# A change to a kernel

A Trainium2 kernel in raw Bass. Each change is traced through the code before it is run; then its result is given, and at the end why.

## The inputs

From the reference program:

~~~python
D_MODEL = 2048
BATCH = 1
SEQ = 256
DEPTH = 1
CHUNK = 64
D_MIX = D_MODEL
D_CONV = D_MIX // 2
D_MLSTM = D_MIX - D_CONV
CONV_K = 3
M_HEADS = 8
M_HEAD_DIM = D_MLSTM // M_HEADS
D_IN = 3 * D_CONV + 4 * D_MLSTM + 2 * M_HEADS
PEER_HEADS = 8
N_KEYS = 128
N_EXPERTS = N_KEYS * N_KEYS
PEER_TOPK = 16
PEER_QDIM = 256
PEER_HALF = PEER_QDIM // 2
PEER_BLOCK = 128
ALPHA = (2 * DEPTH) ** 0.25
BETA = (8 * DEPTH) ** -0.25
LN_EPS = 1e-5
Q_BLOCK = 128
D_MIX_2 = D_MODEL
HGRN_WIDTH = D_MIX_2 // 2
HGRN_DK = 128
HGRN_HEADS = HGRN_WIDTH // HGRN_DK
HGRN_DV = HGRN_WIDTH // HGRN_HEADS
FOX_WIDTH = D_MIX_2 - HGRN_WIDTH
FOX_HEAD_DIM = 128
FOX_HEADS = FOX_WIDTH // FOX_HEAD_DIM
D_FF = ((8 * D_MODEL // 3 + 255) // 256) * 256
CONV_WIDTH = 3
EPS = 1e-6
FOX_GATE_BIAS_OFFSET = 2.0
IN_SIZES = (HGRN_HEADS * HGRN_DK, HGRN_HEADS * HGRN_DK, HGRN_WIDTH, HGRN_WIDTH,
            FOX_WIDTH, FOX_WIDTH, FOX_WIDTH, FOX_HEADS)
D_IN_2 = sum(IN_SIZES)
def setup_inputs(seed=0):
    out = dict(first_inputs(seed))
    for name, value in second_inputs(seed + 1).items():
        if name != "x":
            out[name + "_2"] = value
    return out
def setup_inputs(seed=0):
    import zlib
    import numpy as np
    out = dict(_drawn_inputs(seed))
    spreads = {}
    factors = {'ln_in_b': 2.806,
     'conv_b': 8.0,
     'mh_norm_g': 4.107,
     'ln1_b': 3.117,
     'ln2_b': 3.267,
     'norm1_gain_2': 2.834,
     'hgrn_norm_gain_2': 7.79,
     'fox_gate_bias_2': 3.011,
     'norm2_gain_2': 11.127,
     'ffn_conv_b_2': 31.701,
     'final_norm_gain_2': 21.442}
    for name, (base, spread) in spreads.items():
        noise = np.random.default_rng([zlib.crc32(name.encode()), seed]).standard_normal(out[name].shape)
        drawn = base * np.exp(spread * noise) if base else spread * noise
        out[name] = __import__('jax').numpy.asarray(drawn.astype(out[name].dtype))
    for name, factor in factors.items():
        out[name] = (out[name] * factor).astype(out[name].dtype)
    return out
~~~

## The kernel

This version passes the check below. Parts that the changes do not touch are left out, as marked.

~~~python
from contextlib import ExitStack
import concourse.bass as bass
from concourse import mybir
F32 = mybir.dt.float32
F32R = mybir.dt.float32r
I32 = mybir.dt.int32
U32 = mybir.dt.uint32
ALU = mybir.AluOpType
ACT = mybir.ActivationFunctionType
AX = mybir.AxisListType.X
ds = bass.ds
P = 128
T = 256
TB = T // P
D = 2048
DC = D // P
W = 512
UC = 4
UNITS = DC // UC
H = 8
# ... lines 21 to 26 left out
FPAIRS = FF // W
NEXP = 16384
NKEY = 128
TOPK = 16
ALPHA = 2.0 ** 0.25
LN_EPS = 1e-5
RMS_EPS = 1e-6
LOWEST = -3.0e38
# ... lines 35 to 40 stand in the diff
def wait_alone(eng, sem, value, passed):
    eng.wait_ge(sem, value).then_inc(passed, 1)
class Chain:
    def __init__(self, eng, sem, passed):
        self.eng, self.sem, self.passed, self.n, self.reg, self.per = eng, sem, passed, 0, None, 0
    def __call__(self, instruction, *signals):
        self.n += 1
        instruction.then_inc(self.sem, 1)
        value = self.n if self.reg is None else self.reg * self.per + self.n
        for s in signals:
            self.eng.wait_ge(self.sem, value).then_inc(s, 1)
        if not signals and self.reg is None:
            self.eng.wait_ge(self.sem, value)
        elif not signals:
            wait_alone(self.eng, self.sem, value, self.passed)
    def enter(self, reg, first, per):
        self.reg, self.per, self.at = reg, per, self.n
        self.n -= first * per
    def leave(self, first, trips):
        made = self.n + first * self.per - self.at
        assert made == self.per, f"the loop's body makes {made} links"
        self.n = self.at + trips * self.per
        self.reg = None
# ... lines 64 to 67 left out
def build(nc, inp, out, ctx):
    def sem(name):
        return ctx.enter_context(nc.semaphore(name))
    class S:
        x_in = sem("x_in")
        norm_in = sem("norm_in")
# ... lines 74 to 82 left out
        pool_passed = sem("pool_passed")
# ... lines 84 to 89 left out
        tm_ready = sem("tm_ready")
        xt_ps = sem("xt_ps")
        xt_hi = sem("xt_hi")
        xt_lo = sem("xt_lo")
# ... lines 94 to 124 left out
        scores_cp = sem("scores_cp")
# ... lines 126 to 128 left out
        dot_done = sem("dot_done")
        dots_ready = sem("dots_ready")
        gelu_ready = sem("gelu_ready")
        ew_ready = sem("ew_ready")
        diag_ready = sem("diag_ready")
# ... lines 134 to 141 stand in the diff
        f_ready = sem("f_ready")
        lnf_ready = sem("lnf_ready")
        b_ready = sem("b_ready")
# ... lines 145 to 175 left out
        final = sem("final")
# ... lines 177 to 180 left out
    def at(name, kb, shape, dt=F32):
        return nc.alloc_sbuf_tensor_at(name, [P, *shape], dt, offset=base + int(kb * K))
# ... lines 183 to 185 left out
    XH = at("XH", 64, [DC, T], F32R)
    XL = at("XL", 80, [DC, T], F32R)
    RES = at("RES", 96, [TB, D])
    MIX = at("MIX", 112, [DC, T])
    GAIN = at("GAIN", 112, [D])
    BIAS = at("BIAS", 120, [D])
    ident = at("ident", 128, [P])
# ... lines 193 to 201 left out
    SM = 137.25
# ... lines 203 to 205 left out
    mv = at("mv", SM + 0.75, [TB, 2])
    rstd = at("rstd", SM + 0.8125, [TB])
    msq = at("msq", SM + 0.84375, [TB])
# ... lines 209 to 218 left out
    PH = 139
# ... lines 220 to 238 left out
    HS = PH + 66.5
# ... lines 240 to 244 left out
    hr = at("hr", HS + 0.625, [H])
    nmax = at("nmax", HS + 0.75, [2, TB])
    psum_ = at("psum_", HS + 0.8125, [2, TB])
    stats = at("stats", HS + 0.875, [TB, 4, 6])
# ... lines 249 to 268 left out
    KE = at("KE", PH + 54.5, [NCH - 1, DH])
    E2 = at("E2", PH + 24, [2, 384])
    PM2 = at("PM2", PH + 27, [2, 384])
# ... lines 272 to 278 stand in the diff
    best = at("best", TK + 2, [2, TOPK])
    bidx = at("bidx", TK + 2.125, [2, TOPK], U32)
# ... lines 281 to 293 left out
    vidx = at("vidx", TK + 3.375, [2, TOPK], U32)
    dots = at("dots", TK + 3.5, [2, TOPK])
    acts = at("acts", TK + 3.625, [2, TOPK])
    ew = at("ew", TK + 3.75, [2, TOPK])
# ... lines 298 to 307 stand in the diff
    al = [at(f"al{k}", PH + 50 + k, [T], F32R) for k in range(2)]
    PS = ctx.enter_context(nc.psum_tensor("PS", [P, 8, 512], F32))
    raw_full = [sem(f"raw_full{k}") for k in range(UNITS)]
    hi_full = [sem(f"hi_full{k}") for k in range(2)]
    lo_full = [sem(f"lo_full{k}") for k in range(2)]
    w_free = [sem(f"w_free{k}") for k in range(2)]
# ... lines 314 to 319 stand in the diff
        if not (isinstance(s, int) and s == 0):
            sp.wait_ge(lo_full[u % 2], (s - 1) * 2 + u // 2 + 1)
        sp.dma_start(raw[u][:], src).then_inc(raw_full[u], 16)
    def split_hi(act, s, u):
        act.wait_ge(raw_full[u], (s + 1) * 16)
        if not (isinstance(s, int) and s == 0 and u < 2):
            act.wait_ge(w_free[u % 2], s * 2 + u // 2)
        act.copy(wh[u % 2][:], raw[u][:]).then_inc(hi_full[u % 2], 1)
    def split_lo(dve, s, u):
        dve.wait_ge(hi_full[u % 2], s * 2 + u // 2 + 1)
        dve.tensor_tensor(wl[u % 2][:], raw[u][:], wh[u % 2][:].bitcast(F32),
                          ALU.subtract).then_inc(lo_full[u % 2], 1)
    def slab_ready(eng, s):
        eng.wait_ge(w_free[1], s * 2 + 2)
    def lead(eng, split, s0):
        split(eng, s0, 0)
        split(eng, s0, 1)
# ... lines 337 to 356 left out
    def pe_slab(pe, half, buf, cm, events=None, slab=None, x_in=None):
        if not (isinstance(half, int) and half == 0):
            pe.wait_ge(evac[buf], half)
        for u in range(UNITS):
# ... lines 361 to 363 left out
            mm_unit(pe, u, buf, cm).then_inc(w_free[u % 2], 1)
            for f in (events or {}).get((slab, u), ()):
                f()
    def mm_unit(pe, u, buf, cm):
        k = u % 2
        if cm:
            o = cm_out(buf)
            for t in range(4):
                for c in range(UC):
                    x = slice(t * P, t * P + P)
                    d = u * UC + c
                    first = u == 0 and c == 0 and t % 2 == 0
                    pe.matmul(o[:, t, :], wh[k][:, c, x], XH[:, d, :], start=first, stop=False,
                              skip_group_check=True)
                    pe.matmul(o[:, t, :], wh[k][:, c, x], XL[:, d, :], start=False, stop=False,
                              skip_group_check=True)
                    m = pe.matmul(o[:, t, :], wl[k][:, c, x], XH[:, d, :], start=False,
                                  stop=d == DC - 1, skip_group_check=True)
            return m
        o = tm_out(buf)
        for tb in range(TB):
            y = slice(tb * P, tb * P + P)
            for c in range(UC):
                d = u * UC + c
                pe.matmul(o[:, tb, :], XH[:, d, y], wh[k][:, c, :], start=d == 0, stop=False,
                          skip_group_check=True)
                pe.matmul(o[:, tb, :], XH[:, d, y], wl[k][:, c, :], start=False, stop=False,
                          skip_group_check=True)
                m = pe.matmul(o[:, tb, :], XL[:, d, y], wh[k][:, c, :], start=False,
                              stop=d == DC - 1, skip_group_check=True)
# ... lines 394 to 418 stand in the diff
    def mix_lo(dve, n, g):
        dve.wait_ge(S.mix_hi, 4 * n + g + 1)
        dve.tensor_tensor(XL[:, 4 * g:4 * g + 4, :], MIX[:, 4 * g:4 * g + 4, :],
                          XH[:, 4 * g:4 * g + 4, :].bitcast(F32), ALU.subtract).then_inc(S.mix_lo, 1)
# ... lines 423 to 426 left out
    def _(sp):
        def row(v, n):
            return v.partition_broadcast(P)
        for tb in range(TB):
            sp.dma_start(RES[:, tb, :], inp["x"][0].rearrange("(b p) d -> b p d", p=P)[tb]).then_inc(S.x_in, 16)
        sp.dma_start(GAIN[:], row(inp["ln_in_g"], D)).then_inc(S.norm_in, 16)
        sp.dma_start(BIAS[:], row(inp["ln_in_b"], D)).then_inc(S.norm_in, 16)
        sp.wait_ge(S.stage_clear, 1)
        sp.dma_start(stage[0:24, 0, :], inp["conv_w"][0].rearrange("j (c p) -> (j c) p", p=P)).then_inc(S.stage_in, 16)
        sp.dma_start(stage[24:32, 0, :], inp["conv_b"][0].rearrange("(c p) -> c p", p=P)).then_inc(S.stage_in, 16)
        sp.dma_start(stage[32:48, 0, :], inp["hgrn_lb_param_2"].rearrange("l (c p) -> (l c) p", p=P)).then_inc(S.stage_in, 16)
# ... lines 438 to 441 left out
        sp.dma_start(stage[FC:2 * FC, 2, :], inp["ffn_conv_b_2"][0].rearrange("(c p) -> c p", p=P)).then_inc(S.stage_in, 16)
        sp.dma_start(bgate[:], row(inp["b_gate"][0], 16)).then_inc(S.small_in, 16)
        sp.dma_start(fbias[:], row(inp["fox_gate_bias_2"][0], H)).then_inc(S.small_in, 16)
        sp.dma_start(hgain[:], row(inp["hgrn_norm_gain_2"][0], DH)).then_inc(S.small_in, 16)
        sp.dma_start(mhg[:], row(inp["mh_norm_g"][0], HW)).then_inc(S.small_in, 16)
        w_in = w_view(inp["w_in"])
        sp.dma_start(wg_raw[:], w_in[:, :, 14 * W:14 * W + 16]).then_inc(S.small_in, 16)
        def stream(s0, w, c0, n):
            if s0 == 0:
                for u in range(UNITS):
                    load_unit(sp, 0, u, w[:, u * UC:(u + 1) * UC, c0:c0 + W])
                s0, c0, n = 1, c0 + W, n - 1
            with sp.Fori(0, n) as i:
                for u in range(UNITS):
                    load_unit(sp, i + s0, u, w[:, u * UC:(u + 1) * UC, ds(i * W + c0, W)])
        stream(0, w_in, 6 * W, 6)
        stream(6, w_in, 2 * W, 4)
        stream(10, w_in, 0, 2)
        stream(12, w_in, 12 * W, 2)
        stream(S_OUT, w_view(inp["w_out"]), 0, 2)
        sp.wait_ge(S.mix_lo, 4)
        sp.dma_start(GAIN[:], row(inp["ln1_g"][0], D)).then_inc(S.norm_in, 16)
        sp.dma_start(BIAS[:], row(inp["ln1_b"][0], D)).then_inc(S.norm_in, 16)
        keys = inp["peer_keys"][0].rearrange("h q n c -> (h q) n c")
        for n in range(2 * H):
            sp.dma_start(KR[:, n, :], keys[n]).then_inc(S.keys_in, 16)
        stream(S_OUT + 2, w_view(inp["w_out"]), 2 * W, 2)
        stream(S_WQ, w_view(inp["peer_wq"]), 0, 4)
# ... lines 470 to 481 stand in the diff
        stream(S_IN2 + 2, w_in2, 0, 2)
        stream(S_IN2 + 4, w_in2, 4 * W, 2)
        stream(S_IN2 + 6, w_in2, 8 * W, 6)
        stream(S_IN2 + 12, w_in2, 6 * W, 2)
        w_out2 = w_view(inp["w_out_2"])
        def load_out(j):
            for u in range(UNITS):
                r = (u + UNITS // 2) % UNITS * UC
                load_unit(sp, S_OUT2 + j, u, w_out2[:, r:r + UC, j * W:(j + 1) * W])
# ... lines 491 to 493 left out
        sp.dma_start(GAIN[:], row(inp["norm2_gain_2"][0], D)).then_inc(S.norm_in, 16)
        load_out(2)
        load_out(3)
        wgt, wup = w_view(inp["w_ffn_gate_2"]), w_view(inp["w_ffn_up_2"])
        with sp.Fori(0, FPAIRS) as i:
# ... lines 499 to 505 left out
        sp.wait_ge(S.tm_ready, 8)
        sp.dma_start(GAIN[:], row(inp["final_norm_gain_2"], D)).then_inc(S.norm_in, 16)
        for tb in range(TB):
            sp.wait_ge(S.final, tb + 1)
            sp.dma_start(out[0].rearrange("(b p) d -> b p d", p=P)[tb], RES[:, tb, :]).then_inc(S.stored, 16)
        sp.wait_ge(S.stored, 16 * TB)
    @block.gpsimd
    def _(pool):
        link = Chain(pool, S.pool_chain, S.pool_passed)
# ... lines 515 to 532 left out
        def gather(buf, idx, k, table, sem):
            pool.indirect_dma_start(buf[:], None, table, bass.IndirectOffsetOnAxis(ap=idx[:, k:k + 1], axis=0),
                                    ).then_inc(sem, 16)
        def u_row(s, tb, k, first):
            if not (first and k < RING):
                wait_alone(pool, S.dot_done, s * TOPK + k - RING + 1, S.pool_passed)
            gather(ub[k % RING], uidx[:, tb, :], k, inp["peer_u"][0], u_full[k % RING])
        def v_row(s, tb, k, first):
            if first and k == 0:
                pool.wait_ge(w_free[1], 2 * S_WQ + 8)
            if not (first and k < RING):
                wait_alone(pool, S.v_done, s * TOPK + k - RING + 1, S.pool_passed)
            gather(vb[k % RING], vidx[:, tb, :], k, inp["peer_v"][0], v_full[k % RING])
        def step(s, tb, first=False):
            wait_alone(pool, S.uidx_ready, s + 1, S.pool_passed)
            for k in range(TOPK):
                u_row(s, tb, k, first)
                if not first:
                    v_row(s - 1, 1 - tb, k, isinstance(s, int) and s == 1)
        step(0, 0, True)
        step(1, 1)
        with pool.Fori(1, H) as i:
# ... lines 555 to 561 stand in the diff
        def root(n, x):
            act.wait_ge(S.square_ready, n + 1)
            act.activation(x, x, ACT.Sqrt).then_inc(S.root_ready, 1)
        root(0, rstd[:])
        act.wait_ge(S.small_in, 80)
        act.copy(wg_h[:], wg_raw[:]).then_inc(S.wg_hi, 1)
        lead(act, split_hi, S_IN)
        x_hi(act, 0)
        def q_out(dst, scale):
            def f(s):
                slab_ready(act, s)
                act.activation(dst[:, 4 * (s % 2):4 * (s % 2) + 4, :], cm_out(s % 2), ACT.Copy,
                               scale=scale).then_inc(evac[s % 2], 1)
            return f
        def v_out(s):
            slab_ready(act, s)
            act.copy(VX[:, :, 4 * (s % 2):4 * (s % 2) + 4, 0:DH],
# ... lines 579 to 635 left out
        x_hi(act, 1)
        def pq_out(s):
            slab_ready(act, s)
            j = s - S_WQ
            act.copy(PQ[:, 4 * j:4 * j + 4, :], cm_out(s % 2)).then_inc(evac[s % 2], 1)
        def scores_out(q):
            for tb in range(TB):
                n = TB * q + tb
                act.wait_ge(S.score_ps, n + 1)
                act.copy(SC[:, tb, 2 * q:2 * q + 2, :, :],
                         PS[:, 4 + n % 4, :].rearrange("p (h c k) -> p h c k", h=2, c=2)).then_inc(S.scores_cp, 1)
        def soft(n, par):
            act.wait_ge(S.soft_arg, n + 1)
            act.activation(eexp[:], tops[:], ACT.Exp, bias=nmx[:, 0:1], accum_out=esum[:]).then_inc(S.soft_exp, 1)
        act.wait_ge(S.tm_ready, 4)
        run_slabs(act, split_hi, S_WQ, 4, plan(
            each(pq_out, S_WQ, 4),
# ... lines 653 to 663 stand in the diff
        soft(1, 1)
# ... lines 665 to 678 stand in the diff
        def part(x, j):
            return x[:, 4 * j:4 * j + 4, :]
        def f_out(s):
# ... lines 682 to 693 left out
        def gq_out(s):
            slab_ready(act, s)
            j = s % 2
            act.activation(part(G_Q, j), cm_out(j), ACT.Copy, scale=SCALE).then_inc(evac[j], 1)
            act.wait_ge(S.ke_arg, j + 1)
            act.activation(part(G_E, j), part(G_E, j), ACT.Exp).then_inc(S.expe_ready, 1)
        def nb_exp(j):
            act.wait_ge(S.q_decayed, j + 1)
            act.activation(part(G_K, j), part(G_B, j), ACT.Exp, scale=-1.0).then_inc(S.expnb_ready, 1)
        def fqk_out(dst, scale):
            def f(s):
                slab_ready(act, s)
                act.wait_ge(S.k_decayed, 2)
                act.activation(part(dst, s % 2), cm_out(s % 2), ACT.Copy, scale=scale).then_inc(evac[s % 2], 1)
            return f
        def tm_copy(dst):
            def f(s):
                slab_ready(act, s)
                act.copy(dst[:, :, W * (s % 2):W * (s % 2) + W], tm_out(s % 2)).then_inc(evac[s % 2], 1)
# ... lines 713 to 722 left out
        def g_step(n):
            if n < H:
# ... lines 725 to 729 left out
                act.copy(KE[CHUNK:P, 1, :], kt[CHUNK:P, 0, :]).then_inc(S.g_ke, 1)
            if n >= 2:
                act.wait_ge(S.g_o, n - 1)
                act.copy(GO[:, n - 2, :, :], PS[:, 7, 0:T].rearrange("p (b d) -> p b d", b=TB)).then_inc(S.g_ocp, 1)
        def a_step(n):
            if 2 <= n < H + 2:
# ... lines 736 to 739 left out
                act.copy(PM2[:, g % 2, :], PS[:, 5, 0:384]).then_inc(S.a_pTcp, 1)
# ... lines 741 to 749 left out
        run_slabs(act, split_hi, S_IN2, 14, plan(
            [(j, 3, lambda j=j: outs2[j](S_IN2 + j)) for j in range(13)],
            [(0, 1, wf_split), (*slot(GATES2), a_gates)],
            [(1 + j, 0, lambda j=j: f_log(j)) for j in range(2)],
# ... lines 754 to 760 stand in the diff
        slab_ready(act, S_OUT2 - 1)
        act.wait_ge(S.mix_a, H)
        mix_hi(act, 0)
        split_hi(act, S_OUT2, 1)
# ... lines 765 to 767 left out
        mix_hi(act, 2)
        turned_out(S.g_turn, 1)
        act.wait_ge(S.mix_y, 4)
# ... lines 771 to 777 stand in the diff
            if not (isinstance(n, int) and n == 0):
                act.wait_ge(S.ff_up, n)
            for t in range(4):
                w2 = cols[:, 2, ds(n * 4 + t, 1)] if not isinstance(n, int) else cols[:, 2, 4 * n + t:4 * n + t + 1]
                b = cols[:, 2, ds(n * 4 + t + FC, 1)] if not isinstance(n, int) else cols[:, 2, FC + 4 * n + t:FC + 4 * n + t + 1]
                a = act.activation(FY[:, t, :], cm_out(0)[:, t, :], ACT.Identity, bias=b, scale=w2)
# ... lines 784 to 787 left out
        def ff_pair(n, s, first=False):
            for u in range(2 if first else 0, UNITS):
                split_hi(act, s, u)
            split_hi(act, s + 1, 0)
            split_hi(act, s + 1, 1)
            gate_conv(n, s)
            split_hi(act, s + 1, 2)
            gate_silu(n)
            split_hi(act, s + 1, 3)
        ff_pair(0, S_FF, True)
        with act.Fori(1, FPAIRS) as i:
            ff_pair(i, i * 2 + S_FF)
        act.wait_ge(S.ff_up, FPAIRS)
        def down_hi(j, s):
            for u in range(UNITS):
                split_hi(act, s, u)
                act.copy(ah[u % 2][:], FA[:, ds(j * UNITS + u, 1), :].rearrange("p o n -> p (o n)")
                         if not isinstance(j, int) else FA[:, j * UNITS + u, :]).then_inc(S.ah_full, 1)
# ... lines 806 to 812 stand in the diff
        def inverse_root(n, x, src, eps):
            dve.tensor_scalar(x, src, eps, None, ALU.add).then_inc(S.square_ready, 1)
            dve.wait_ge(S.root_ready, n + 1)
            link(dve.reciprocal(x, x))
        def row_stats(tb, q):
            return dve.bn_stats(stats[:, tb, q, :], RES[:, tb, q * W:(q + 1) * W])
        def moments():
# ... lines 820 to 826 stand in the diff
            for tb in range(TB):
                link(dve.scalar_tensor_tensor(RES[:, tb, :], RES[:, tb, :], mv[:, tb, 0:1], GAIN[:],
# ... lines 829 to 840 stand in the diff
            link(dve.tensor_tensor(msq[:], msq[:], mv[:, :, 1], ALU.add))
            inverse_root(n, rstd[:], msq[:], RMS_EPS)
            dve.wait_ge(S.norm_in, norms_in)
            for tb in range(TB):
                dve.scalar_tensor_tensor(dst[:, tb, :], RES[:, tb, :], rstd[:, tb:tb + 1], GAIN[:],
                                         ALU.mult, ALU.mult).then_inc(ready, 1)
        def x_lead(n, s0):
            split_lo(dve, s0, 0)
            x_lo(dve, n, 0, 5)
            split_lo(dve, s0, 1)
            x_lo(dve, n, 5, 8)
        for tb in range(TB):
            dve.wait_ge(S.x_in, 32)
            for q in range(4):
                a = row_stats(tb, q)
        link(a)
        layer_norm(0, 32, S.tm_ready)
# ... lines 858 to 860 left out
        dve.tensor_tensor(wg_l[:], wg_raw[:], wg_h[:].bitcast(F32), ALU.subtract).then_inc(S.wg_lo, 1)
# ... lines 862 to 893 left out
        def m_gates():
# ... lines 895 to 900 left out
            dve.scalar_tensor_tensor(GP1[:, :, 32:32 + H], glog[:, :, H:16], 0.0, gln[:, :, H:16], ALU.min,
                                     ALU.subtract).then_inc(S.gates_tm, 1)
# ... lines 903 to 966 left out
        def res_add(scale):
            def f(s):
# ... lines 969 to 971 left out
                link(dve.scalar_tensor_tensor(r, r, scale, tm_out(s % 2), ALU.mult, ALU.add), evac[s % 2])
                dve.wait_ge(evac[s % 2], s // 2 + 1)
                for tb in range(TB):
                    a = row_stats(tb, q)
# ... lines 976 to 978 left out
        def bound_arg():
            link(dve.tensor_tensor(lbm[:], cols[:, 0, 32:40], cols[:, 0, 40:48], ALU.max))
            dve.tensor_tensor(lb0[:], cols[:, 0, 32:40], lbm[:], ALU.subtract)
            link(dve.tensor_tensor(lb1[:], cols[:, 0, 40:48], lbm[:], ALU.subtract), S.lb_arg)
        def bound():
            dve.wait_ge(S.lb_exp, 2)
            link(dve.tensor_tensor(lbs[:], lb0[:], lb1[:], ALU.add))
            link(dve.reciprocal(lbs[:], lbs[:]))
            link(dve.tensor_tensor(lb[:], lb0[:], lbs[:], ALU.mult))
            link(dve.tensor_scalar(omlb[:], lb[:], -1.0, 1.0, ALU.mult, ALU.add))
# ... lines 989 to 995 stand in the diff
            link(dve.match_replace(spare, dst[:, 0:8], vals, LOWEST))
            link(dve.max(dst[:, 8:16], spare))
            link(dve.max_index(idx[:, 8:16], dst[:, 8:16], spare))
        def route_keys(n, tb, h):
            src = SC[:, tb, ds(h, 1), :, :].rearrange("p o a k -> p (o a) k") if not isinstance(h, int) else SC[:, tb, h, :, :]
            link(dve.tensor_copy(sc[:], src))
            for a in range(2):
                top16(sc[:, a, :], sc2[:, a, :], best[:, a, :], bidx[:, a, :])
            link(dve.tensor_copy(bidf[:], bidx[:]))
            link(dve.tensor_tensor(cand[:], bcast(best[:, 0, :].unsqueeze(2), [TOPK, TOPK]),
                                   bcast(best[:, 1, :].unsqueeze(1), [TOPK, TOPK]), ALU.add))
        def route_pairs(n, tb):
            if not (isinstance(n, int) and n == 0):
                wait_alone(dve, S.soft_exp, n, S.dve_passed)
            c1, c2 = cand[:].rearrange("p a b -> p (a b)"), cand2[:].rearrange("p a b -> p (a b)")
            top16(c1, c2, tops[:], topj[:])
            dve.tensor_scalar(nmx[:], tops[:, 0:1], -1.0, None, ALU.mult).then_inc(S.soft_arg, 1)
            dve.tensor_scalar(tij[:, 0, :], topj[:], 4, None, ALU.logical_shift_right)
            link(dve.tensor_scalar(tij[:, 1, :], topj[:], 15, None, ALU.bitwise_and))
            link(dve.tensor_copy(tijf[:], tij[:]))
            for a in range(2):
                link(dve.tensor_tensor(hot[:, a, :, :], bcast(iota_f[:].unsqueeze(1), [TOPK, TOPK]),
                                       bcast(tijf[:, a, :].unsqueeze(2), [TOPK, TOPK]), ALU.is_equal))
                link(dve.tensor_tensor(hot[:, a, :, :], hot[:, a, :, :],
                                       bcast(bidf[:, a, :].unsqueeze(1), [TOPK, TOPK]), ALU.mult))
            link(dve.tensor_reduce(eids[:], hot[:], AX, ALU.add))
            link(dve.scalar_tensor_tensor(eidf[:], eids[:, 0, :], float(NKEY), eids[:, 1, :], ALU.mult, ALU.add))
            dve.tensor_copy(uidx[:, tb, :], eidf[:]).then_inc(S.uidx_ready, 1)
            dve.wait_ge(S.soft_exp, n + 1)
            link(dve.reciprocal(rsum[:], esum[:]))
            link(dve.tensor_scalar(gate[:, tb, :], eexp[:], rsum[:, 0:1], None, ALU.mult))
        def dot_rows(n, tb, k0=0, k1=TOPK):
            if k0 == 0:
                dve.tensor_copy(vidx[:, tb, :], uidx[:, tb, :])
            for k in range(k0, k1):
                dve.wait_ge(u_full[k % RING], (n * (TOPK // RING) + k // RING + 1) * 16)
                dve.tensor_tensor_reduce(ub[k % RING][:], ub[k % RING][:], RES[:, tb, :], 1.0, 0.0, ALU.mult,
                                         ALU.add, dots[:, tb, k:k + 1]).then_inc(S.dot_done, 1)
            if k1 == TOPK:
                dve.wait_ge(S.dot_done, (n + 1) * TOPK).then_inc(S.dots_ready, 1)
        def weights(n, tb):
# ... lines 1037 to 1044 stand in the diff
            dve.wait_ge(S.scores_cp, 1)
            route_keys(0, 0, 0)
        run_slabs(dve, split_lo, S_WQ, 4, plan(
            [(1, 2, first_keys), (1, 3, lambda: route_pairs(0, 0))],
            [(2 + k // 4, k % 4, lambda k=k: dot_rows(0, 0, k, k + 1)) for k in range(EARLY)]))
        dve.wait_ge(S.scores_cp, 2)
# ... lines 1051 to 1074 stand in the diff
            dve.wait_ge(S.wf_hi, 1)
            dve.tensor_tensor(wf_l[:], wf_raw[:], wf_h[:].bitcast(F32), ALU.subtract).then_inc(S.wf_lo, 1)
        def clear():
# ... lines 1078 to 1082 left out
        def f_fix(j):
            dve.wait_ge(evac[j], S_IN2 // 2 + 1)
            for h in range(4 * j, 4 * j + 4):
                a = dve.tensor_scalar(G_F[:, h, :], G_F[:, h, :], omlb[:, h:h + 1], lb[:, h:h + 1], ALU.mult, ALU.add)
            link(a, S.f_ready)
        def f_cumulate(j):
            dve.wait_ge(S.lnf_ready, j + 1)
            for h in range(4 * j, 4 * j + 4):
                a = dve.tensor_tensor_scan(G_B[:, h, :], smask[:], G_E[:, h, :], 0.0, ALU.mult, ALU.add)
            link(a, S.b_ready)
        def q_fix(j):
# ... lines 1094 to 1100 left out
            dve.wait_ge(evac[j], S_IN2 // 2 + 2)
# ... lines 1102 to 1109 left out
        def a_gates():
# ... lines 1111 to 1116 left out
            dve.scalar_tensor_tensor(GP2[:, :, 0:H], glog[:, :, 0:H], 0.0, gln[:, :, 0:H], ALU.min,
                                     ALU.subtract).then_inc(S.gates_tm, 1)
# ... lines 1119 to 1126 left out
        def g_step(n):
            if n >= 1:
# ... lines 1129 to 1134 left out
                for c in (1, 2):
                    link(dve.scalar_tensor_tensor(ST[:, c, :], ST[:, c - 1, :], dcay[:, h, c:c + 1],
                                                  PS[:, 6, c * P:c * P + P], ALU.mult, ALU.add))
# ... lines 1138 to 1143 left out
        def g_norm(tb):
# ... lines 1145 to 1148 left out
            link(b)
            for h in range(H):
                b = dve.bn_aggr(hmv[:, h, :], hstat[:, h, :])
# ... lines 1152 to 1158 stand in the diff
            dve.wait_ge(evac[half], S_OUT2 // 2)
            for tb in range(TB):
                hh = GO[:, 4 * half:4 * half + 4, tb, :]
                gg = G_G[:, tb, half * W:(half + 1) * W].rearrange("p (h d) -> p h d", d=DH)
                a = dve.tensor_tensor(hh, hh, gg, ALU.mult)
            link(a, S.g_y)
        def a_step(n):
            if n < H:
# ... lines 1167 to 1170 left out
                for a, tb in ((0, 0), (P, 1), (2 * P, 1)):
                    b = dve.scalar_tensor_tensor(E2[:, e, a:a + P], PS[:, 4, a:a + P], bcol[:, tb, h:h + 1],
                                                 maskneg[:, a:a + P], ALU.add, ALU.add)
# ... lines 1174 to 1185 left out
        run_slabs(dve, split_lo, S_IN2, 14, plan(
# ... lines 1187 to 1196 left out
        split_lo(dve, S_OUT2, 0)
        mix_lo(dve, 1, 0)
        split_lo(dve, S_OUT2, 1)
        g_gate(1)
        mix_lo(dve, 1, 1)
# ... lines 1202 to 1208 stand in the diff
                cols[:, a[0], 4 * n + t + a[1]:4 * n + t + a[1] + 1]
        def gate_taps(n):
            dve.wait_ge(S.ff_y, n + 1)
            for back, place in ((1, (1, FC)), (2, (1, 0))):
                for t in range(4):
                    a = dve.scalar_tensor_tensor(FY[:, t, back:], cm_out(0)[:, t, 0:T - back], col(place, n, t),
                                                 FY[:, t, back:], ALU.mult, ALU.add)
# ... lines 1216 to 1223 left out
        def ff_pair(n, s, first=False):
            if not first:
# ... lines 1226 to 1241 left out
        def down_lo(j, s):
            for u in range(UNITS):
                split_lo(dve, s, u)
                dve.wait_ge(S.ah_full, j * UNITS + u + 1)
                dve.tensor_tensor(al[u % 2][:], FA[:, ds(j * UNITS + u, 1), :].rearrange("p o n -> p (o n)")
                                  if not isinstance(j, int) else FA[:, j * UNITS + u, :],
                                  ah[u % 2][:].bitcast(F32), ALU.subtract).then_inc(S.al_full, 1)
        down_lo(0, S_DOWN)
        with dve.Fori(1, NDOWN) as i:
# ... lines 1251 to 1253 left out
        for tb in range(TB):
            for b in range(4):
                r = RES[:, tb, b * W:(b + 1) * W]
                a = dve.tensor_tensor(r, r, PS[:, 4 * tb + b, :], ALU.add)
            link(a)
# ... lines 1259 to 1273 stand in the diff
                y = slice(tb * P, tb * P + P)
                o = PS[:, 6, tb * width:(tb + 1) * width]
                for d in range(DC):
                    pe.matmul(o, XH[:, d, y], h[:, d, :], start=d == 0, stop=False)
                    pe.matmul(o, XH[:, d, y], l[:, d, :], start=False, stop=False)
                    m = pe.matmul(o, XL[:, d, y], h[:, d, :], start=False, stop=d == DC - 1)
            m.then_inc(S.gate_ps, 1)
        def gates_turn(n, src):
            pe.wait_ge(S.gates_tm, n + 1)
            for tb in range(TB):
                m = pe.transpose(PS[:, 7, tb * P:tb * P + P], src[:, tb, :], ident[:])
            m.then_inc(S.gates_T, 1)
        def gates_return(n, src):
            pe.wait_ge(S.gates_cm, n + 1)
            for tb in range(TB):
                m = pe.transpose(PS[:, 6, tb * P:tb * P + P], src[:, tb * P:tb * P + P], ident[:])
# ... lines 1290 to 1345 left out
        def scores(q):
            pe.wait_ge(evac[q % 2], (S_WQ + q) // 2 + 1)
            for tb in range(TB):
                n = TB * q + tb
                if n >= 4:
                    pe.wait_ge(S.scores_cp, n - 3)
# ... lines 1352 to 1356 left out
        for s in range(S_WQ, S_WQ + 4):
            pe_slab(pe, s // 2, s % 2, True, wq_events, s - S_WQ, (S.xt_lo, 13) if s == S_WQ else None)
        scores(3)
        pe.wait_ge(S.scores_cp, 8)
        def v_rows(n, tb, start=False):
            for k in range(TOPK):
                pe.wait_ge(v_full[k % RING], (n * (TOPK // RING) + k // RING + 1) * 16)
                pe.wait_ge(S.diag_ready, n * TOPK + k + 1)
                for b in range(4):
                    m = pe.matmul(PS[:, 4 * tb + b, :], diag[:, k, :], vb[k % RING][:, b * W:(b + 1) * W],
                                  start=start and k == 0, stop=False, skip_group_check=True)
# ... lines 1368 to 1380 stand in the diff
                pe.wait_ge(S.g_ke, h + 1)
                if h == 0:
                    pe.wait_ge(S.c_ready, 1)
                    pe.wait_ge(evac[0], S_IN2 // 2 + 3)
                    pe.wait_ge(evac[1], S_IN2 // 2 + 3)
# ... lines 1386 to 1391 left out
            if n >= 2:
# ... lines 1393 to 1397 left out
                for tb in range(TB):
                    o = PS[:, 7, tb * P:tb * P + P]
                    pe.matmul(o, AT[:, g % 2, tb, :], G_V[:, tb, g * DH:(g + 1) * DH], start=True, stop=True,
                              skip_group_check=True)
# ... lines 1402 to 1421 left out
        def a_step(n):
# ... lines 1423 to 1430 left out
            if n < H:
                if n == 0:
                    pe.wait_ge(evac[0], S_IN2 // 2 + 5)
                    pe.wait_ge(evac[1], S_IN2 // 2 + 5)
# ... lines 1435 to 1441 left out
            if n >= 3:
# ... lines 1443 to 1445 left out
                pe.wait_ge(evac[g // 4], S_IN2 // 2 + 6)
# ... lines 1447 to 1450 left out
                pe.matmul(PS[:, 6, P:T], FV[:, 1, v], PM2[:, e, T:384], start=False, stop=True,
                          skip_group_check=True).then_inc(S.a_out, 1)
# ... lines 1453 to 1472 left out
        def down(j, s, first=False):
            for u in range(UNITS):
# ... lines 1475 to 1484 left out
                m.then_inc(w_free[k], 1)
# ... lines 1486 to 1490 left out
        pe.wait_ge(w_free[1], 2 * (S_DOWN + NDOWN))
# ... lines 1492 to 1510 left out
~~~

## The check

Each version is built for the chip and then run in the instruction-level simulator with its race detector on. The run must end, and the outputs must be finite and agree with the reference within bounds. A version can fail by a data race, a semaphore race, a deadlock, NaN or inf, wrong values, a read of memory that it has not written, or a refusal by the build. The simulator fills memory that was never written with NaN and refuses most reads of bytes that still belong to an earlier tile. The race detector takes semaphore waits and drains, with what follows from them, as order. Queue order serves between TensorE's matmuls and transposes, except in the row-tile case below; on another engine it does not order a compute instruction's write after an earlier compute instruction's read, whatever the distance. It also counts as data races, when nothing orders them, two engines on one PSUM bank and 32-partition quadrant, reads included; two matmuls from different row tiles of one tiling mode into one bank and quadrant; and two Pool instructions in which different Q7 cores both read or both write the same 16 partitions, the cores being counted from each operand's start partition. A wait on an engine's compute instruction covers its earlier compute instructions. Most reads of SBUF or PSUM bytes last written under another tensor's name are refused, padding included.

## Change 1, to the kernel above

~~~diff
--- before.py
+++ after.py
@@ -35,6 +35,9 @@
 SCALE = float(DH) ** -0.5
 RING = 4
 EARLY = 8
+LAST = 2 * H - 1
+DVE_ROWS = (5, 7, 9, 11, 13, 15)
+PE_ROWS = tuple(k for k in range(TOPK) if k not in DVE_ROWS)
 S_IN, S_OUT, S_WQ, S_IN2, S_OUT2, S_FF, S_DOWN = 0, 14, 18, 22, 36, 40, 62
 NDOWN = FC // UC
 GATES2, HEADS2, ATTN = 7, 11, 43
@@ -134,8 +137,7 @@
         v_done = sem("v_done")
         acc_done = sem("acc_done")
         ffsum = sem("ffsum")
-        ln2_done = sem("ln2_done")
-        nrm = sem("nrm")
+        v_added = sem("v_added")
         nrm_used = sem("nrm_used")
         lb_arg = sem("lb_arg")
         lb_exp = sem("lb_exp")
@@ -272,7 +274,7 @@
     PQ = at("PQ", 112, [DC, T])
     KR = at("KR", PH, [DC, P])
     KX = at("KX", PH + 50.5, [DC, P])
-    SC = at("SC", PH + 32, [TB, H + 1, 2, NKEY])
+    SC = at("SC", PH + 32, [TB, H, 2, NKEY])
     TK = PH + 58.5
     sc = at("sc", TK, [2, NKEY])
     sc2 = at("sc2", TK + 1, [2, NKEY])
@@ -298,10 +300,11 @@
     cand = at("cand", TK + 4, [TOPK, TOPK])
     cand2 = at("cand2", TK + 5, [TOPK, TOPK])
     hot = at("hot", TK + 6, [2, TOPK, TOPK])
-    diag = at("diag", 120, [TOPK, P])
+    diag = at("diag", PH + 50.5, [TOPK, P])
+    GAIN3 = at("GAIN3", 56, [D])
     ub = [at(f"ub{k}", PH + 8 * k, [D]) for k in range(RING)]
     vb = [at(f"vb{k}", 64 + 8 * k, [D]) for k in range(RING)]
-    NRM = at("NRM", PH, [TB, D])
+    NRM = at("NRM", PH + 32, [TB, D])
     FA = at("FA", PH, [FC, T])
     FY = at("FY", PH + 44, [4, T])
     ah = [at(f"ah{k}", PH + 48 + k, [T], F32R) for k in range(2)]
@@ -314,6 +317,7 @@
     evac = [sem(f"evac{k}") for k in range(2)]
     u_full = [sem(f"u_full{k}") for k in range(RING)]
     v_full = [sem(f"v_full{k}") for k in range(RING)]
+    last_full = [sem(f"last_full{k}") for k in range(RING)]
     def w_view(w):
         return w[0].rearrange("(c p) n -> p c n", p=P)
     def load_unit(sp, s, u, src):
@@ -394,25 +398,24 @@
         return m
     def bank4(b):
         return PS[:, b, :].rearrange("p (c n) -> p c n", n=P)
-    def turn_x(pe, n, src):
-        for g in range(8):
-            tb, q = g // 4, g % 4
+    def turn_x(pe, n, src, tbs=(0, 1)):
+        for tb in tbs:
             pe.wait_ge(S.tm_ready, 2 * n + tb + 1)
-            if g >= 4:
-                pe.wait_ge(S.xt_lo, 8 * n + g - 3)
-            for c in range(4):
-                m = pe.transpose(bank4(4 + g % 4)[:, c, :], src[:, tb, (4 * q + c) * P:(4 * q + c + 1) * P], ident[:])
-            m.then_inc(S.xt_ps, 1)
+            for q in range(4):
+                for c in range(4):
+                    m = pe.transpose(bank4(4 * tb + q)[:, c, :], src[:, tb, (4 * q + c) * P:(4 * q + c + 1) * P],
+                                     ident[:])
+                m.then_inc(S.xt_ps, 1)
     def x_part(x, g):
         return x[:, 4 * (g % 4):4 * (g % 4) + 4, (g // 4) * P:(g // 4 + 1) * P]
-    def x_hi(act, n):
-        for g in range(8):
+    def x_hi(act, n, g0=0, g1=8):
+        for g in range(g0, g1):
             act.wait_ge(S.xt_ps, 8 * n + g + 1)
-            act.copy(x_part(XH, g), bank4(4 + g % 4)).then_inc(S.xt_hi, 1)
+            act.copy(x_part(XH, g), bank4(g)).then_inc(S.xt_hi, 1)
     def x_lo(dve, n, g0=0, g1=8):
         for g in range(g0, g1):
             dve.wait_ge(S.xt_hi, 8 * n + g + 1)
-            dve.tensor_tensor(x_part(XL, g), bank4(4 + g % 4), x_part(XH, g).bitcast(F32),
+            dve.tensor_tensor(x_part(XL, g), bank4(g), x_part(XH, g).bitcast(F32),
                               ALU.subtract).then_inc(S.xt_lo, 1)
     def mix_hi(act, g):
         act.copy(XH[:, 4 * g:4 * g + 4, :], MIX[:, 4 * g:4 * g + 4, :]).then_inc(S.mix_hi, 1)
@@ -470,12 +473,13 @@
         w_in2 = w_view(inp["w_in_2"])
         for u in range(UNITS):
             load_unit(sp, S_IN2, u, w_in2[:, u * UC:(u + 1) * UC, 2 * W:3 * W])
-        sp.wait_ge(S.ffsum, 8)
+        sp.wait_ge(S.scores_cp, 8)
         sp.dma_start(GAIN[:], row(inp["ln2_g"][0], D)).then_inc(S.norm_in, 16)
         sp.dma_start(BIAS[:], row(inp["ln2_b"][0], D)).then_inc(S.norm_in, 16)
+        sp.wait_ge(w_free[1], 2 * S_IN2)
+        sp.dma_start(GAIN3[:], row(inp["norm1_gain_2"][0], D)).then_inc(S.norm_in, 16)
+        sp.wait_ge(S.ffsum, 8)
         sp.dma_start(wf_raw[:], w_in2[:, :, 14 * W:14 * W + H]).then_inc(S.wf_in, 16)
-        sp.wait_ge(S.ln2_done, 2)
-        sp.dma_start(GAIN[:], row(inp["norm1_gain_2"][0], D)).then_inc(S.norm_in, 16)
         with sp.Fori(0, 1) as i:
             for u in range(UNITS):
                 load_unit(sp, i + S_IN2 + 1, u, w_in2[:, u * UC:(u + 1) * UC, ds(i * W + 3 * W, W)])
@@ -555,7 +559,13 @@
             for tb in range(TB):
                 step(i * 2 + tb, tb)
         for k in range(TOPK):
-            v_row(2 * H - 1, 1, k, False)
+            if k < RING:
+                wait_alone(pool, S.dot_done, (LAST + 1) * TOPK - RING + k + 1, S.pool_passed)
+            elif k - RING in DVE_ROWS:
+                wait_alone(pool, S.v_added, DVE_ROWS.index(k - RING) + 1, S.pool_passed)
+            else:
+                wait_alone(pool, S.v_done, LAST * TOPK + PE_ROWS.index(k - RING) + 1, S.pool_passed)
+            gather(ub[k % RING], vidx[:, LAST % 2, :], k, inp["peer_v"][0], last_full[k % RING])
     @block.scalar
     def _(act):
         link = Chain(act, S.act_chain, S.act_passed)
@@ -653,11 +663,11 @@
             [(q + 1, 1, lambda q=q: scores_out(q)) for q in range(3)],
             [(1, 3, lambda: soft(0, 0))]))
         scores_out(3)
-        def weigh(n, tb, first=False):
+        def weigh(n, tb, first=False, rows=range(TOPK)):
             act.wait_ge(S.dots_ready, n + 1)
             act.activation(acts[:, tb, :], dots[:, tb, :], ACT.Gelu).then_inc(S.gelu_ready, 1)
             act.wait_ge(S.ew_ready, n + 1)
-            for k in range(TOPK):
+            for k in rows:
                 if not first:
                     act.wait_ge(S.v_done, (n - 1) * TOPK + k + 1)
                 act.activation(diag[:, k, :], ident[:], ACT.Copy, scale=ew[:, tb, k:k + 1]).then_inc(S.diag_ready, 1)
@@ -665,14 +675,19 @@
         weigh(0, 0, True)
         soft(2, 0)
         weigh(1, 1)
-        with act.Fori(1, H) as i:
+        with act.Fori(1, H - 1) as i:
             for tb in range(TB):
                 soft(i * 2 + tb + 1, 1 - tb)
                 weigh(i * 2 + tb, tb)
-        lead(act, split_hi, S_IN2)
-        root(4, rstd[:])
-        root(5, rstd[:])
-        x_hi(act, 2)
+        soft(LAST, 1)
+        weigh(LAST - 1, 0)
+        weigh(LAST, 1, rows=PE_ROWS)
+        split_hi(act, S_IN2, 0)
+        split_hi(act, S_IN2, 1)
+        for tb in range(TB):
+            root(4 + 2 * tb, rstd[:, tb:tb + 1])
+            root(5 + 2 * tb, rstd[:, tb:tb + 1])
+            x_hi(act, 2, 4 * tb, 4 * tb + 4)
         def wf_split():
             act.wait_ge(S.wf_in, 16)
             act.copy(wf_h[:], wf_raw[:]).then_inc(S.wf_hi, 1)
@@ -754,7 +769,7 @@
             [(2 + j, 1, lambda j=j: b_exp(j)) for j in range(2)],
             [(3 + j, 0, lambda j=j: nb_exp(j)) for j in range(2)],
             [(*slot(HEADS2 + n), lambda n=n: g_step(n)) for n in range(H + 2)],
-            [(10, 2, lambda: root(6, hr[:])), (10, 3, lambda: root(7, hr[:]))],
+            [(10, 2, lambda: root(8, hr[:])), (10, 3, lambda: root(9, hr[:]))],
             [(*divmod(ATTN + n, UNITS), lambda n=n: a_step(n)) for n in range(H + 2)],
             [(13, 2, lambda: turned_out(S.g_turn, 0))]))
         split_hi(act, S_OUT2, 0)
@@ -771,7 +786,7 @@
         mix_hi(act, 3)
         run_slabs(act, split_hi, S_OUT2, 4, {})
         lead(act, split_hi, S_FF)
-        root(8, rstd[:])
+        root(10, rstd[:])
         x_hi(act, 3)
         def gate_conv(n, s):
             slab_ready(act, s)
@@ -806,7 +821,7 @@
         down_hi(0, S_DOWN)
         with act.Fori(1, NDOWN) as i:
             down_hi(i, i + S_DOWN)
-        root(9, rstd[:])
+        root(11, rstd[:])
     @block.vector
     def _(dve):
         link = Chain(dve, S.dve_chain, S.dve_passed)
@@ -820,7 +835,7 @@
             for tb in range(TB):
                 a = dve.bn_aggr(mv[:, tb, :], stats[:, tb, :, :])
             link(a)
-        def layer_norm(n, norms_in, ready, again=False):
+        def layer_norm(n, norms_in, ready):
             moments()
             inverse_root(n, rstd[:], mv[:, :, 1], LN_EPS)
             dve.wait_ge(S.norm_in, norms_in)
@@ -829,12 +844,6 @@
                                               ALU.subtract, ALU.mult))
                 link(dve.scalar_tensor_tensor(RES[:, tb, :], RES[:, tb, :], rstd[:, tb:tb + 1], BIAS[:],
                                               ALU.mult, ALU.add), ready)
-                if again:
-                    dve.wait_ge(ready, tb + 1)
-                    for q in range(4):
-                        a = row_stats(tb, q)
-            if again:
-                link(a)
         def rms_norm(n, dst, norms_in, ready):
             moments()
             link(dve.tensor_tensor(msq[:], mv[:, :, 0], mv[:, :, 0], ALU.mult))
@@ -989,7 +998,6 @@
         run_slabs(dve, split_lo, S_OUT, 4, plan(each(res_add(ALPHA), S_OUT, 4), [(1, 1, bound_arg), (2, 1, bound)]))
         layer_norm(3, 64, S.tm_ready)
         x_lead(1, S_WQ)
-        link(dve.memset(SC[:, :, H, :, :], 0.0))
         def top16(vals, spare, dst, idx):
             link(dve.max(dst[:, 0:8], vals))
             dve.max_index(idx[:, 0:8], dst[:, 0:8], vals)
@@ -1037,8 +1045,9 @@
             dve.wait_ge(S.gelu_ready, n + 1)
             dve.tensor_tensor(ew[:, tb, :], acts[:, tb, :], gate[:, tb, :], ALU.mult).then_inc(S.ew_ready, 1)
         def expert_step(n, tb, h_next, done=0):
-            route_keys(n + 1, 1 - tb, h_next)
-            route_pairs(n + 1, 1 - tb)
+            if h_next is not None:
+                route_keys(n + 1, 1 - tb, h_next)
+                route_pairs(n + 1, 1 - tb)
             dot_rows(n, tb, done)
             weights(n, tb)
         def first_keys():
@@ -1051,24 +1060,58 @@
         expert_step(0, 0, 0, EARLY)
         dve.wait_ge(S.scores_cp, 8)
         expert_step(1, 1, 1)
-        with dve.Fori(1, H) as i:
+        with dve.Fori(1, H - 1) as i:
             link.enter(i, 1, 50)
             for tb in range(TB):
                 expert_step(i * 2 + tb, tb, i + tb)
-        link.leave(1, H - 1)
-        dve.wait_ge(S.v_done, 2 * H * TOPK)
-        dve.wait_ge(S.acc_done, 1)
-        for tb in range(TB):
+        link.leave(1, H - 2)
+        expert_step(LAST - 1, 0, H - 1)
+        dve.wait_ge(S.v_done, (LAST - 1) * TOPK)
+        expert_step(LAST, 1, None)
+        def last_row(k):
+            dve.wait_ge(last_full[k % RING], (k // RING + 1) * 16)
+            link(dve.scalar_tensor_tensor(RES[:, 1, :], ub[k % RING][:], ew[:, 1, k:k + 1], RES[:, 1, :],
+                                          ALU.mult, ALU.add), S.v_added)
+        def second_norms(tb, scale):
             for b in range(4):
                 r = RES[:, tb, b * W:(b + 1) * W]
-                dve.scalar_tensor_tensor(r, r, ALPHA, PS[:, 4 * tb + b, :], ALU.mult, ALU.add).then_inc(S.ffsum, 1)
+                dve.scalar_tensor_tensor(r, r, scale, PS[:, 4 * tb + b, :], ALU.mult, ALU.add).then_inc(S.ffsum, 1)
             dve.wait_ge(S.ffsum, 4 * tb + 4)
             for b in range(4):
                 a = row_stats(tb, b)
-        link(a)
-        layer_norm(4, 96, S.ln2_done, True)
-        rms_norm(5, NRM, 112, S.tm_ready)
-        x_lead(2, S_IN2)
+            link(a)
+            link(dve.bn_aggr(mv[:, tb, :], stats[:, tb, :, :]))
+            r1 = rstd[:, tb:tb + 1]
+            inverse_root(4 + 2 * tb, r1, mv[:, tb, 1:2], LN_EPS)
+            dve.wait_ge(S.norm_in, 112)
+            link(dve.scalar_tensor_tensor(RES[:, tb, :], RES[:, tb, :], mv[:, tb, 0:1], GAIN[:],
+                                          ALU.subtract, ALU.mult))
+            link(dve.scalar_tensor_tensor(RES[:, tb, :], RES[:, tb, :], r1, BIAS[:], ALU.mult, ALU.add))
+            for b in range(4):
+                a = row_stats(tb, b)
+            link(a)
+            link(dve.bn_aggr(mv[:, tb, :], stats[:, tb, :, :]))
+            m1 = msq[:, tb:tb + 1]
+            link(dve.tensor_tensor(m1, mv[:, tb, 0:1], mv[:, tb, 0:1], ALU.mult))
+            link(dve.tensor_tensor(m1, m1, mv[:, tb, 1:2], ALU.add))
+            inverse_root(5 + 2 * tb, r1, m1, RMS_EPS)
+            dve.scalar_tensor_tensor(NRM[:, tb, :], RES[:, tb, :], r1, GAIN3[:], ALU.mult,
+                                     ALU.mult).then_inc(S.tm_ready, 1)
+        link(dve.tensor_scalar(RES[:, 1, :], RES[:, 1, :], ALPHA, None, ALU.mult))
+        dve.wait_ge(S.v_done, LAST * TOPK)
+        second_norms(0, ALPHA)
+        for k in DVE_ROWS[:2]:
+            last_row(k)
+        x_lo(dve, 2, 0, 4)
+        for k in DVE_ROWS[2:]:
+            last_row(k)
+        dve.wait_ge(S.acc_done, 1)
+        second_norms(1, 1.0)
+        split_lo(dve, S_IN2, 0)
+        x_lo(dve, 2, 4, 5)
+        dve.wait_ge(S.tm_ready, 6)
+        split_lo(dve, S_IN2, 1)
+        x_lo(dve, 2, 5, 8)
         dve.wait_ge(S.xt_lo, 24)
         dve.engine_nop().then_inc(S.nrm_used, 1)
         def wf_split():
@@ -1152,7 +1195,7 @@
             link(b)
             link(dve.tensor_tensor(hr[:], hmv[:, :, 0], hmv[:, :, 0], ALU.mult))
             link(dve.tensor_tensor(hr[:], hr[:], hmv[:, :, 1], ALU.add))
-            inverse_root(6 + tb, hr[:], hr[:], RMS_EPS)
+            inverse_root(8 + tb, hr[:], hr[:], RMS_EPS)
             link(dve.tensor_tensor(hh, hh, bcast(hr[:].unsqueeze(2), [H, DH]), ALU.mult))
             link(dve.tensor_tensor(hh, hh, bcast(hgain[:].unsqueeze(1), [H, DH]), ALU.mult))
         def g_gate(half):
@@ -1202,7 +1245,7 @@
         mix_lo(dve, 1, 2)
         mix_lo(dve, 1, 3)
         run_slabs(dve, split_lo, S_OUT2, 4, plan(each(res_add(1.0), S_OUT2, 4)))
-        rms_norm(8, NRM, 128, S.tm_ready)
+        rms_norm(10, NRM, 128, S.tm_ready)
         x_lead(3, S_FF)
         def col(a, n, t):
             return cols[:, a[0], ds(n * 4 + (t + a[1]), 1)] if not isinstance(n, int) else \
@@ -1259,15 +1302,16 @@
             for b in range(4):
                 a = row_stats(tb, b)
         link(a)
-        rms_norm(9, RES, 144, S.final)
+        rms_norm(11, RES, 144, S.final)
     @block.tensor
     def _(pe):
         pe.wait_ge(S.ident_ready, 1)
         pe.wait_ge(S.stage_in, 7 * 16)
+        turn_x(pe, 0, RES)
+        pe.wait_ge(S.xt_lo, 4)
         for a in range(3):
             m = pe.transpose(PS[:, 3, a * P:a * P + P], stage[:, a, :], ident[:])
         m.then_inc(S.cols_ps, 1)
-        turn_x(pe, 0, RES)
         def gate_logits(width, h, l, ready):
             pe.wait_ge(ready, 1)
             for tb in range(TB):
@@ -1368,13 +1412,22 @@
                 m.then_inc(S.v_done, 1)
         v_rows(0, 0, True)
         v_rows(1, 1, True)
-        with pe.Fori(1, H) as i:
+        with pe.Fori(1, H - 1) as i:
             for tb in range(TB):
                 v_rows(i * 2 + tb, tb)
-        pe.wait_ge(S.v_done, 2 * H * TOPK)
+        v_rows(LAST - 1, 0)
+        for j, k in enumerate(PE_ROWS):
+            if j == 6:
+                turn_x(pe, 2, NRM, (0,))
+            pe.wait_ge(last_full[k % RING], (k // RING + 1) * 16)
+            pe.wait_ge(S.diag_ready, LAST * TOPK + j + 1)
+            for b in range(4):
+                m = pe.matmul(PS[:, 4 + b, :], diag[:, k, :], ub[k % RING][:, b * W:(b + 1) * W],
+                              start=False, stop=False, skip_group_check=True)
+            m.then_inc(S.v_done, 1)
+        pe.wait_ge(S.v_done, LAST * TOPK + len(PE_ROWS))
         pe.nop().then_inc(S.acc_done, 1)
-        pe.wait_ge(S.ffsum, 8)
-        turn_x(pe, 2, NRM)
+        turn_x(pe, 2, NRM, (1,))
         def g_step(n):
             if 1 <= n <= H:
                 h = n - 1
~~~

### Trace

1. Hunks in order.
- Constants: LAST=15, DVE_ROWS of 6, PE_ROWS=(0,1,2,3,4,6,8,10,12,14).
- Semaphores: ln2_done and nrm leave; v_added and last_full[4] arrive.
- SBUF: SC loses its ninth head, diag moves to PH+50.5, GAIN3 at 56, NRM moves to PH+32.
- turn_x/x_hi/x_lo use bank g (0..7) instead of 4+g%4.
- SP: ln2 rows load after scores_cp 8, GAIN3 after w_free[1] 44, wf_raw after ffsum 8.
- Pool: the last 16 v rows go into ub.
- ACT: loop shortened and tail unrolled; roots renumbered.
- DVE: route 16 dropped, six rows added on DVE, norms per token block.
- PE: cols transposes follow turn_x(0); last rows interleave with turn_x(2).

2. Space. SC is 2·8·2·128·4 = 16 KiB, PH+32..48, and NRM now covers exactly that. SC's last read is route_keys(15), whose `link(dve.tensor_copy(sc[:], src))` precedes the NRM write on DVE. ub (PH..32) stays clear of NRM, which is needed because rows still gather while NRM is live. diag is 8 KiB, PH+50.5..58.5, ending at TK, on top of KX. Is KX still read when ACT first writes diag? scores_out(3) made ACT wait for `score_ps` 8, after PE's last score matmul. Closed.

3. GAIN3 at 56..64. The line placing raw/wh/wl is left out; sizes 32+16+16 KiB and the guards fit wl[1]. `sp.wait_ge(w_free[1], 2 * S_IN2)` is 44, two per slab for slabs 0..21, so PE has finished with it. The next writer, `split_lo(dve, S_IN2, 1)`, follows `dve.wait_ge(S.tm_ready, 6)`, signalled by the second NRM instruction, the last GAIN3 read. norm_in is 32+32+32+16 = 112, the value awaited; nothing later has added to it. Later waits of 128 and 144 still fit.

4. GAIN/BIAS (112..128) now load during the expert loop. Old diag at 120 is gone; PQ (112..128) was read by the score matmuls, which precede `scores_cp` 8. Clean.

5. turn_x banks. At n=0 banks 0..3 receive block 0. cols then writes bank 3 after `pe.wait_ge(S.xt_lo, 4)`: the fourth x_lo read bank 3, and it waited for ACT's read. Could this deadlock? Only if DVE waits for cols_ps before x_lo. Lines 858-860 and 862-893, where that wait probably sits, are left out; every printed norm is followed straight by x_lead, so no cycle is shown. For n=1 the slab entry wait is xt_lo 13, meaning g=0..4 read, so banks 0..3 are free when buffer 0 starts. Blocks are gated by tm_ready, after residual reads of the slab banks.

6. Loop counts. `Fori(1, H-1)` gives i=1..6, n=2..13. On ACT soft runs 3..14 there, then soft(15), weigh(14), weigh(15): each soft once. DVE: n=12 routes h=6, n=13 routes 14 with h=7, then `expert_step(LAST - 1, 0, H - 1)` routes 15 with h=7. uidx_ready reaches 16, what Pool's step(15) needs. `link.leave(1, H - 2)` counts six trips of 50. Good.

7. Without route 16, what protects vidx[:,1], overwritten at the start of dot_rows(15) while gathers of step 13 might read it? Formerly soft_exp followed weigh, which awaited v_done. Now `dve.wait_ge(S.v_done, (LAST - 1) * TOPK)` = 224 = all of step 13's rows. The replacement is exact.

8. Pool tail. k=0..3 wait dot_done 253..256: the dot of row 12+k, last user of that ub slot. k=4 waits v_done 241 (row 0), k=8 waits 245 (row 4), k=9 waits v_added 1 (row 5), k=10 waits v_done 246 (row 6), k=15 waits v_added 4 (row 11). Each names the slot's previous consumer. last_full[k%4] counts one gather at a time, 16 to 64, with no overlap.

9. Does the interleave hang? DVE's second_norms(0) needs v_done 240 and roots 4 and 5. ACT reaches root(4) after weigh(15), which needs v_done up to 239, and two split_hi whose loads were issued before. PE does rows 0,1,2,3,4,6, then the turn awaits tm_ready 5 from DVE. Row 6's gather needs only row 2. DVE then does rows 5 and 7 (gathers need rows 1 and 3), then x_lo 0..3, needing x_hi, needing the turn. Gathers 8 and 9 need rows 4 and 5; PE continues with 8, DVE with 9. Rows 10 to 15 alternate likewise. acc_done comes at v_done 250 = 240+10. No cycle.

10. PSUM in that stretch: PE adds into banks 4..7 (block 1) while DVE reads 0..3; the turn overwrites 0..3 only after tm_ready 5, hence after ffsum 4. ACT and DVE then read 0..3 with x_hi/x_lo ordered by xt_hi. second_norms(1) reads 4..7 after acc_done; the turn of block 1 waits for tm_ready 6. XH/XL overlie vb; x_hi waits for xt_ps, issued by PE after v_rows(14), whose reads it covers.

11. Same-engine hazards on DVE. RES[:,1] is scaled by ALPHA after dot reads: dot_rows ends with a wait on dot_done 256. ew[:,1] is written without a link, then used as a scalar; the ALPHA `link` waits on a later DVE instruction and so covers it. The Trainium skill warns that an unfenced statistic is read stale; this one is fenced. last_row links each accumulate. In second_norms, stats, mv, msq and rstd columns are linked or fenced by root_ready. Operands are legal: one PSUM tensor input at most, SBUF inputs starting at partition 0.

12. Sums: block 1 is ALPHA·RES + six DVE rows, then `second_norms(1, 1.0)` adds PSUM with all other rows. diag_ready is 240+j+1, matching ACT's ten increments in PE_ROWS order. Roots 4..7 alternate identically on ACT and DVE; 8..11 shift consistently.

13. Late reuse: NRM at rms_norm(10) overlaps FA and FY. FY's first write by ACT follows slab_ready of S_FF, after PE's transposes. KE and other phase-two writers over diag and ub come after PE's rows through the slab waits or nrm_used (xt_lo 24); some of those lines are left out.

14. Forecast: the riskiest new access is the gather of last rows into ub beside dots and two consumers, closed by the dot_done 253+k, v_done and v_added waits. The residual doubt is the unseen cols_ps consumer. The printed lines point to a pass.

Verdict before the run: it passes the check (chance of passing: 77 in 100).

### Result

The version passed the check.

## Why change 1 passed

A near version failed with a data race:

~~~text
RaceCondition: Single-core race (core 0)
WRITE(vidx_161) without proper synchronization with prior op READ(vidx_161) that updates v_full3 to 896, but this WRITE only waited on v_full3 >= 880.
Prior Instruction I-1261 :  PL DMACopy out=[dt.float32@vb3_177_set:[[2048, 128], [1, 2048]]] in=[dt.float32@in_peer_v_set:[[2048, 16384], [1, 2048]], dt.uint32@vidx_161_set+31:[[32, 128], [1, 1]], R[Pool_last_index_1259]] queue=qPoolDynamic mode=Copy oob_is_err=True cce_op=AluOpType.bypass single_packet=False ant_dge_precooked=False  update:S[v_full3]+=16
Current Instruction I-4081 : DVE TensorCopy out=[dt.uint32@vidx_161_set+16:[[32, 128], [1, 16]]] in=[dt.uint32@uidx_160_set+16:[[32, 128], [1, 16]]] 
~~~

From that version to this one:

~~~diff
--- before.py
+++ after.py
@@ -318,4 +318,5 @@
     u_full = [sem(f"u_full{k}") for k in range(RING)]
     v_full = [sem(f"v_full{k}") for k in range(RING)]
+    last_full = [sem(f"last_full{k}") for k in range(RING)]
     def w_view(w):
         return w[0].rearrange("(c p) n -> p c n", p=P)
@@ -565,5 +566,5 @@
             else:
                 wait_alone(pool, S.v_done, LAST * TOPK + PE_ROWS.index(k - RING) + 1, S.pool_passed)
-            gather(ub[k % RING], vidx[:, LAST % 2, :], k, inp["peer_v"][0], v_full[k % RING])
+            gather(ub[k % RING], vidx[:, LAST % 2, :], k, inp["peer_v"][0], last_full[k % RING])
     @block.scalar
     def _(act):
@@ -1066,7 +1067,8 @@
         link.leave(1, H - 2)
         expert_step(LAST - 1, 0, H - 1)
+        dve.wait_ge(S.v_done, (LAST - 1) * TOPK)
         expert_step(LAST, 1, None)
         def last_row(k):
-            dve.wait_ge(v_full[k % RING], (LAST * (TOPK // RING) + k // RING + 1) * 16)
+            dve.wait_ge(last_full[k % RING], (k // RING + 1) * 16)
             link(dve.scalar_tensor_tensor(RES[:, 1, :], ub[k % RING][:], ew[:, 1, k:k + 1], RES[:, 1, :],
                                           ALU.mult, ALU.add), S.v_added)
@@ -1418,5 +1420,5 @@
             if j == 6:
                 turn_x(pe, 2, NRM, (0,))
-            pe.wait_ge(v_full[k % RING], (LAST * (TOPK // RING) + k // RING + 1) * 16)
+            pe.wait_ge(last_full[k % RING], (k // RING + 1) * 16)
             pe.wait_ge(S.diag_ready, LAST * TOPK + j + 1)
             for b in range(4):
~~~

The risky point is `dve.tensor_copy(vidx[:, tb, :], uidx[:, tb, :])` at the start of `dot_rows(15, 1)`. It overwrites the indices that step 13's gathers read from `vidx[:, 1, :]`.

Before the change, route 16 ordered this write. Its wait on `S.soft_exp` covered `soft(16)`, which ACT issued after `weigh(14)`, and that waited for `S.v_done` up to 13·16+16 = 224. The change drops route 16. Step 15 now passes `None` for `h_next`, so that order is lost.

`dve.wait_ge(S.v_done, (LAST - 1) * TOPK)` restores it: 14·16 = 224. Step 13's row 15 multiplies only after PE waits for `v_full3` at (13·4+3+1)·16 = 896, so the gather has finished reading its indices.

The near version lacked this wait. Its message names that pair: I-1261 reads column 15 of `vidx` (offset +31) and takes `v_full3` to 896. I-4081 writes `vidx` with only 880 known, one gather of that slot short. The exact path to 880 is not derived here.

The deciding rule, from the message, is that a write must be ordered after the earlier read, here by a wait covering it. The Trainium skill on DMA agrees that only the full completion increment shows a DMA has ended.

On a chip. No chip run of this version is shown, and a pass in the simulator leaves that open.

The trace in hindsight. Step 7 decided it: it found the removed `soft_exp` order and the 224 that replaces it, the same pair that the near message names.

Step 5 is false where it says "every printed norm is followed straight by x_lead". After `layer_norm(0, 32, S.tm_ready)` come left-out lines, and `rms_norm(11, RES, 144, S.final)` has no `x_lead` after it.

Step 5's `cols_ps` order, step 3's placing of `wl[1]` and step 13's later writers rested on left-out lines. The pass settles that none of them deadlocks or races in the simulator.

To carry over. When a change peels the last trip of a loop and drops its prefetch, list the waits inside the dropped part and find which of them also ordered a buffer overwrite against DMA gathers still reading their indices.
